# A change to a kernel

A Trainium2 kernel in raw Bass. Each change is traced through the code before it is run; then its result is given, and at the end why.

## The inputs

From the reference program:

~~~python
D_MODEL = 1024
BATCH = 1
SEQ = 256
DEPTH = 2
ROPE_THETA = 10000.0
NORM_EPS = 1e-6
NEG_INF = -1e30
TINY = 1e-30
D_FF = 2816
Q_BLOCK = 128
MLA_HEADS = 8
MLA_NOPE = 64
MLA_ROPE = 32
MLA_V = 64
MLA_Q_LORA = 256
MLA_KV_LORA = 128
GLA_HEADS = 4
GLA_DK = 64
GLA_DV = 128
GLA_GATE_RANK = 16
GLA_GATE_TAU = 16.0
GLA_CHUNK = 64
NSA_HEADS = 16
NSA_KV_GROUPS = 4
NSA_HEAD_DIM = 64
NSA_CMP_LEN = 32
NSA_CMP_STRIDE = 16
NSA_CMP_HIDDEN = 128
NSA_SEL_LEN = 64
NSA_TOP_N = 16
NSA_WINDOW = 512
NSA_Q_BLOCK = 64
NSA_FORCE_SCORE = 1e4
HY_SPLITS = (MLA_Q_LORA, MLA_KV_LORA, MLA_ROPE, GLA_HEADS * GLA_DK, GLA_HEADS * GLA_DK,
             GLA_HEADS * GLA_DV, GLA_GATE_RANK, GLA_HEADS * GLA_DV)
HY_IN = sum(HY_SPLITS)
HY_OUT = MLA_HEADS * MLA_V + GLA_HEADS * GLA_DV
NSA_KV_WIDTH = NSA_KV_GROUPS * NSA_HEAD_DIM
NSA_SPLITS = (NSA_HEADS * NSA_HEAD_DIM,) + (NSA_KV_WIDTH,) * 6 + (NSA_HEADS * 3,)
NSA_IN = sum(NSA_SPLITS)
NSA_OUT = NSA_HEADS * NSA_HEAD_DIM
H_NA = 4
def setup_inputs(seed=0):
    out = dict(first_inputs(seed))
    for name, value in second_inputs(seed + 1).items():
        if name != "x":
            out[name + "_2"] = value
    return out
def setup_inputs(seed=0):
    import zlib
    import numpy as np
    out = dict(_drawn_inputs(seed))
    spreads = {}
    factors = {'mla_q_norm': 8.0,
     'mla_kv_norm': 5.238,
     'gla_out_norm': 5.513,
     'nsa_pos_k': 8.0,
     'q_norm_g_2': 5.713,
     'k_norm_g_2': 5.696,
     'norm2_g_2': 3.517,
     'conv_b_2': 5.088,
     'rpb_2': 4.168}
    for name, (base, spread) in spreads.items():
        noise = np.random.default_rng([zlib.crc32(name.encode()), seed]).standard_normal(out[name].shape)
        drawn = base * np.exp(spread * noise) if base else spread * noise
        out[name] = jnp.asarray(drawn.astype(out[name].dtype))
    for name, factor in factors.items():
        out[name] = (out[name] * factor).astype(out[name].dtype)
    return out
~~~

## The kernel

This version passes the check below. Parts that the changes do not touch are left out, as marked.

~~~python
from contextlib import ExitStack
import numpy as np
import concourse.bass as bass
from concourse import mybir
F32 = mybir.dt.float32
F32R = mybir.dt.float32r
BF16 = mybir.dt.bfloat16
I32 = mybir.dt.int32
ALU = mybir.AluOpType
ACT = mybir.ActivationFunctionType
X_AXIS = mybir.AxisListType.X
P = 128
S = 256
NT = S // P
D = 1024
KD = D // P
# ... lines 17 to 21 left out
UNIT = 2048
S_BANKS = (0, 1, 6, 7)
T_BANKS = (2, 3)
NRAW = 3
NSPLIT = 3
HY_W = dict(cq=256, ckv=128, kr=32, gq=256, gk=256, gv=512, ga=16, gr=512)
HY_ORDER = ("gq", "gk", "ckv", "kr", "ga", "cq", "gv", "gr")
HY_GQ, HY_GK, HY_CKV, HY_KR, HY_GA, HY_CQ, HY_GV, HY_GR = (sum(HY_W[m] for m in HY_ORDER[:i]) for i in range(8))
HY_IN = sum(HY_W.values())
MLA_H, MLA_NOPE, MLA_ROPE, MLA_QK = 8, 64, 32, 96
GLA_H, GLA_DV, GLA_C, GLA_R = 4, 128, 64, 16
# ... lines 33 to 35 left out
NS_IN = sum(NS_W.values())
# ... lines 37 to 48 left out
SEC_KINDS = ((QC, 8, 0, 1, 384), (QD, 12, 8, 4, 384), (QA, 8, 20, 7, 256))
SEC_S, SEC_T, SEC_O = (4, 5), 6, 7
# ... lines 51 to 58 stand in the diff
FFN_NORM = [0, 2, 3, 5, 7, 9]
N_PAR = 26
OUT_UNITS = 4
_at, U = 0, {}
# ... lines 63 to 66 left out
    U[_name] = _at
    _at += _n
N_UNITS = _at
# ... lines 70 to 78 stand in the diff
                                       for n in (FT_GROUPS, FT_A, FT_D))
PROJ0 = {"hy": 0, "nsa": 8, "sec0": 19, "sec1": 29}
# ... lines 81 to 106 left out
        lo, hi = C[name]
# ... lines 108 to 137 left out
        one = tables(t, 500000.0, 16)[f]
# ... lines 139 to 142 left out
def build(nc, stream, consts, gains, conv, x, positions, pos_rows, cmp_w1, cmp_w2, final_gain, gla_gain,
          gla_a2, gla_ba, q_gain2, k_gain2, rpb2, out):
    ctx = ExitStack()
    with ctx:
        def sb(name, shape, dt=F32):
            return ctx.enter_context(nc.sbuf_tensor(name, shape, dt))
        def sem(name):
            return ctx.enter_context(nc.semaphore(name))
        bank = [ctx.enter_context(nc.psum_tensor(f"bank{i}", [P, 512], F32)) for i in range(8)]
        raw = sb("raw", [P, NRAW, UNIT])
        w_hi = sb("w_hi", [P, NSPLIT, UNIT], F32R)
        w_lo = sb("w_lo", [P, NSPLIT, UNIT], F32R)
        X = sb("X", [P, NT, D])
        xt_hi = sb("xt_hi", [P, KD, S], F32R)
        xt_lo = sb("xt_lo", [P, KD, S], F32R)
        proj = sb("proj", [P, NT, NS_IN])
        work = sb("work", [P, 2 * 2048])
        QT = sb("QT", [P, 16 * S])
        KT = sb("KT", [P, 12 * S])
        O = sb("O", [P, NT, D])
        prob = sb("prob", [P, 2048])
# ... lines 164 to 183 left out
        rsin = sb("rsin", [P, 3, 48])
        rcos = sb("rcos", [P, 3, 48])
        neg_half = sb("neg_half", [P, 56])
        ss = sb("ss", [P, 56])
        ms = sb("ms", [P, 56])
        rstd = sb("rstd", [P, 56])
        x_rstd = sb("x_rstd", [P, 11, NT])
# ... lines 191 to 196 left out
        sums = sb("sums", [P, 4, 2])
# ... lines 198 to 202 left out
        def const(name):
            return cst[:, C[name][0]:C[name][1]]
# ... lines 205 to 211 left out
        qk = QT[:, :].rearrange("p (h s) -> p h s", s=S)
        raw_in = [sem(f"raw_in{i}") for i in range(NRAW)]
        hi_done, lo_done = sem("hi_done"), sem("lo_done")
        hi_half, lo_half = sem("hi_half"), sem("lo_half")
        unit_used = sem("unit_used")
# ... lines 217 to 223 left out
        xt_ps, xth, xtl = sem("xt_ps"), sem("xth"), sem("xtl")
        actg_done, mul_done, hh_done, hl_done = sem("actg_done"), sem("mul_done"), sem("hh_done"), sem("hl_done")
        cv_mid, cv_left, cv_done = sem("cv_mid"), sem("cv_left"), sem("cv_done")
        fc_in, fg_done = sem("fc_in"), sem("fg_done")
        pj_evac = sem("pj_evac")
        ft_ready_d, ft_ready_p = sem("ft_ready_d"), sem("ft_ready_p")
        ft_ps, ft_a, ft_d = sem("ft_ps"), sem("ft_a"), sem("ft_d")
        s_done, nm_done, exp_done, t_done = sem("s_done"), sem("nm_done"), sem("exp_done"), sem("t_done")
        pt_evac, pv_done = sem("pt_evac"), sem("pv_done")
        p_scaled = sem("p_scaled")
# ... lines 234 to 241 stand in the diff
                "o", "ms", "rs", "sr", "ot", "sq"))
        c_w, c_dup, c_tp, c_m, c_h, c_b, c_hid, c_kc, c_kr, c_kt, c_kcT, c_s, c_sc, c_e, c_p, c_pt, c_pe, \
            c_gate, c_gt = (sem("c_" + n) for n in (
                "w", "dup", "tp", "m", "h", "b", "hid", "kc", "kr", "kt", "kcT", "s", "sc", "e", "p", "pt", "pe",
                "gate", "gt"))
        b_in = sem("b_in")
        e_sq, e_ms, e_rs, e_m, e_mr = (sem("e_" + n) for n in ("sq", "ms", "rs", "m", "mr"))
        o_part, o_added = sem("o_part"), sem("o_added")
# ... lines 250 to 258 left out
        def ffn_steps(eng, f, triple, aside=None):
# ... lines 260 to 273 left out
            return ccol[:, l, n, c:c + 1] if i is None else ccol[:, l, n, bass.ds(c, 1)]
# ... lines 275 to 281 stand in the diff
            c = (NS_VS, NS_VW)[br] + g * 64
# ... lines 283 to 306 left out
        o_sq = work[:, 1024:2048].rearrange("p (a s) -> p a s", s=S)
        def kind_of(place):
# ... lines 309 to 317 stand in the diff
            if stage == "nsa":
                return [([(lambda t, c=c: proj[:, t, c:c + P]) for c in NSA_TILES[2 * g:2 * g + 2]], P,
# ... lines 320 to 329 left out
        def nsa_keys(ps, g):
            lo, hi = 8 + 4 * (g - 4), 9 + 4 * (g - 4)
            return [(qk[r, k:k + 3:2, :], ps[rows, :].rearrange("p (h s) -> p h s", h=2))
                    for k, rows in ((lo, LOW), (hi, HIGH)) for r in (LOW, HIGH)]
        def gqa_keys_low(ps):
            return [(qk[LOW, 13:15, :], ps[LOW, S:2 * S].unsqueeze(1).to_broadcast([64, 2, S])),
                    (qk[LOW, 15, :], ps[HIGH, S:2 * S])]
        def gqa_keys_high(ps):
# ... lines 338 to 344 stand in the diff
            return 0.125 if stage == "nsa" and g < NS_H // 4 else 1.0
# ... lines 346 to 358 left out
        gla_kd, gla_za, gla_ln, gla_la, gla_kdt = (KT[:, i * 512:(i + 1) * 512] for i in range(5))
# ... lines 360 to 365 stand in the diff
        m_k = work[:, 2048:2048 + 1280].rearrange("p (g s) -> p g s", g=5)
        m_v = work[:, 0:1280].rearrange("p (g s) -> p g s", g=5)
# ... lines 368 to 384 left out
        def rope_heads(eng, lnk, view, off, half, cos_t, sin_t, tmp):
            n = view.shape[1]
            x1 = view[:, :, off:off + half]
            x2 = view[:, :, off + half:off + 2 * half]
            cos = cos_t.unsqueeze(1).to_broadcast([P, n, half])
            sin = sin_t.unsqueeze(1).to_broadcast([P, n, half])
            t1 = tmp[:, 0:n * half].rearrange("p (h d) -> p h d", h=n)
            t2 = tmp[:, n * half:2 * n * half].rearrange("p (h d) -> p h d", h=n)
            rotate(eng, lnk, x1, x2, cos, sin, t1, t2)
# ... lines 394 to 467 left out
        def _(pe):
# ... lines 469 to 480 left out
            def row_of_rstd(f):
                if f == 0:
                    pe.wait_ge(const_ready, 1)
                pe.wait_ge(diag_done, f + 1)
# ... lines 485 to 491 stand in the diff
                    dst = out_bank[:, t * 256:t * 256 + width]
                    for k in range(KD):
                        if first_turn is not None and t == 0:
                            pe.wait_ge(xtl, 8 * first_turn + k + 1)
                        tok = slice(t * P, (t + 1) * P)
                        cols = slice(k * 256, k * 256 + width)
# ... lines 498 to 504 stand in the diff
                for k in range(KD):
                    cols = slice(k * 256, k * 256 + 48)
# ... lines 507 to 509 left out
                ins.then_inc(unit_used, 1)
            def project(stage, u0, blocks, turn, after=None):
                p0 = PROJ0[stage]
                for c, width in enumerate(blocks):
                    if c >= 4:
                        pe.wait_ge(pj_evac, p0 + c - 3)
                    if stage == "nsa" and c == G_BLOCK:
                        gates(u0 + c, bank[c % 4][0:48, 0:S])
# ... lines 518 to 523 stand in the diff
            def mix_out(m):
                u0 = U[f"mix{m}"]
                turn = TURN[f"m{m}"]
                for c in range(OUT_UNITS):
                    u = u0 + c
                    pe.wait_ge(lo_done, u + 1)
                    sl = u % 3
# ... lines 531 to 597 left out
            def feature_major(stage, lo=0, hi=None):
                a0, d0 = FT_A0[stage], FT_D0[stage]
                for g, (srcs, rows, _) in list(enumerate(ft_groups(stage)))[lo:hi]:
                    before = ft_before(stage, g)
                    if before is not None:
                        if before % 2 == 0:
                            pe.wait_ge(ft_a, a0 + before // 2 + 1)
                        else:
                            pe.wait_ge(ft_d, d0 + before // 2 + 1)
                    for n, src in enumerate(srcs):
# ... lines 608 to 614 stand in the diff
                        return
# ... lines 616 to 639 left out
                def values(m):
                    if m < 0:
# ... lines 642 to 647 stand in the diff
                    ob = bank[4 + pair % 2]
                    if stage == "nsa" and br == 0:
# ... lines 650 to 663 left out
                                          stop=last).then_inc(pv_done, 1)
# ... lines 665 to 670 stand in the diff
            def sec_mixer(l):
# ... lines 672 to 869 left out
            def hybrid_step(c):
# ... lines 871 to 881 left out
                if c == 4:
                    pe.wait_ge(g_ev, 2)
                    for t in range(NT):
                        ins = pe.matmul(bank[7][:, t * 256:(t + 1) * 256], gla_aT[0:GLA_R + 1, t * P:(t + 1) * P],
# ... lines 886 to 898 stand in the diff
                        for t in range(NT):
                            ins = pe.transpose(bank[4][:, (a * 2 + t) * P:(a * 2 + t + 1) * P],
                                               proj[:, t, HY_CQ + a * P:HY_CQ + (a + 1) * P], ident)
                    ins.then_inc(mla_tp, 1)
# ... lines 903 to 908 stand in the diff
                    for t in range(NT):
                        for h in range(GLA_H):
# ... lines 911 to 916 left out
                    for t in range(NT):
                        for a in range(2):
# ... lines 919 to 929 stand in the diff
                            cols = slice(k * 768 + c0, k * 768 + c0 + n)
                            o = bank[UQ_BANKS[t][c0 // 512]][:, 0:n]
# ... lines 932 to 942 stand in the diff
                    for a in range(2):
                        ins = pe.matmul(bank[GLA_KV_BANKS[c]][:, a * 256:(a + 1) * 256],
# ... lines 945 to 952 stand in the diff
                st = gla_st.rearrange("p (a c v) -> p a c v", a=2, c=4)
                for t in range(NT):
# ... lines 955 to 983 stand in the diff
                        for t in range(NT):
                            c = 512 + (2 * b + kk) * P
# ... lines 986 to 998 stand in the diff
# ... lines 999 to 1057 left out
            norm(0)
# ... lines 1059 to 1064 stand in the diff
            norm(2)
# ... lines 1066 to 1070 left out
            pe.wait_ge(pj_evac, PROJ0["nsa"] + len(NSA_BLOCKS))
            wait_ft("nsa")
# ... lines 1073 to 1082 left out
        def _(act):
# ... lines 1084 to 1088 left out
            def split(u, i=None):
                if u >= N_UNITS:
                    return
                sl = u % NSPLIT
# ... lines 1093 to 1099 stand in the diff
                    if r:
# ... lines 1101 to 1103 left out
                    act.activation(squared[:, t, half], X[:, t, half], ACT.Square,
                                   accum_out=ss[:, q:q + 1]).then_inc(sq_done, 1)
# ... lines 1106 to 1129 left out
            def project(stage, u0, blocks, after=None, before=None):
                for c, width in enumerate(blocks):
                    if before:
                        before(c)
                    split(u0 + c + NSPLIT)
                    act.wait_ge(unit_used, u0 + c + 1)
                    if stage == "nsa" and c == G_BLOCK:
                        act.activation(gate_t, bank[c % 4][0:48, 0:S], ACT.Copy).then_inc(pj_evac, 1)
                        continue
                    r, at = {"hy": 1, "nsa": 4}[stage], sum(blocks[:c])
                    if c == 0:
                        act.wait_ge(rstd_done, r + 1)
                    for t in range(NT):
                        ins = act.activation(proj[:, t, at:at + width], bank[c % 4][:, t * 256:t * 256 + width], ACT.Copy,
                                             scale=x_rstd[:, r, t:t + 1])
                    ins.then_inc(pj_evac, 1)
                    if after:
                        after(c)
# ... lines 1148 to 1306 left out
            def feature_major(stage, lo=0, hi=None):
                g0 = FT_G0[stage]
                for g, (srcs, rows, dst) in list(enumerate(ft_groups(stage)))[lo:hi]:
                    if g % 2:
# ... lines 1311 to 1320 stand in the diff
                        ins.then_inc(ft_a, 1)
# ... lines 1322 to 1328 stand in the diff
                    act.wait_ge(nm_done, j0 + i + 1)
                    if i >= 4:
                        act.wait_ge(t_done, j0 + i - 3)
                    for qt in range(NT):
                        n = ncols(job, qt)
                        act.activation(p_of(i, qt, 0, n), bank[S_BANKS[i % 4]][:, qt * S:qt * S + n], ACT.Exp,
                                       bias=negmax[:, i % 4, qt:qt + 1],
                                       accum_out=sums[:, i % 4, qt:qt + 1]).then_inc(exp_done, 1)
                def evac(i):
                    act.wait_ge(t_done, j0 + i + 1)
                    if i >= 2:
                        act.wait_ge(pv_done, j0 + i - 1)
                    n = P * len(pt_blocks(jobs[i]))
                    act.activation(pts_of(i, 0, n), bank[T_BANKS[i % 2]][:, 0:n], ACT.Copy).then_inc(pt_evac, 1)
                for m in range(n_duos(stage) + 2):
# ... lines 1344 to 1349 stand in the diff
                    pair_out(stage, pair_done(stage, m - 2))
            def hybrid_step(c):
                if c == 3:
                    act.wait_ge(g_tp, 1)
                    act.activation(gla_q, bank[4][:, :], ACT.Copy, scale=0.125).then_inc(g_ev, 1)
                    act.wait_ge(g_tp, 3)
                    act.wait_ge(g_evd, 1)
                    act.activation(gla_aT[0:GLA_R, :], bank[6][0:GLA_R, 0:S], ACT.Copy).then_inc(g_ev, 1)
# ... lines 1358 to 1403 left out
            def pair_out(stage, pair):
# ... lines 1405 to 1407 left out
                act.activation(xt_hi[:, pair + (4 if stage == "mla" else 0), :], bank[4 + pair % 2][:, 0:S],
                               ACT.Copy).then_inc(xth, 1)
# ... lines 1410 to 1412 left out
            act.wait_ge(rope_arg, 1)
# ... lines 1414 to 1449 stand in the diff
            norm(3)
# ... lines 1451 to 1463 left out
        def _(dve):
# ... lines 1465 to 1469 left out
            def split(u, i=None):
                if u >= N_UNITS:
# ... lines 1472 to 1479 stand in the diff
                dve.wait_ge(sq_done, 4 * r + 4)
                link(dve.tensor_scalar(ms[:, 0:NT], ss[:, 0:4:2], 1.0 / D, EPS, ALU.mult, ALU.add))
# ... lines 1482 to 1521 left out
            def project(u0, blocks, after=None, before=None):
                for c in range(len(blocks)):
                    if before:
                        before(c)
                    split(u0 + c + NSPLIT)
                    if after:
                        after(c)
# ... lines 1529 to 1733 left out
            def feature_major(stage, lo=0, hi=None):
                g0 = FT_G0[stage]
                for g, (srcs, rows, dst) in list(enumerate(ft_groups(stage)))[lo:hi]:
                    if g % 2 == 0:
                        continue
                    dve.wait_ge(ft_ps, g0 + g + 1)
                    if stage == "nsa" and g == 5:
                        for to, src in nsa_keys(bank[ft_bank(stage, g)], g):
                            ins = dve.tensor_copy(to, src)
                        ins.then_inc(ft_d, 1)
# ... lines 1744 to 1750 stand in the diff
                        return
# ... lines 1752 to 1764 left out
                def scale(i):
# ... lines 1766 to 1776 left out
                            ins = dve.tensor_scalar(v, v, rsum[:, i % 4, qt:qt + 1], None, ALU.mult)
# ... lines 1778 to 1786 stand in the diff
                for m in (n_duos(stage) - 2, n_duos(stage) - 1):
                    lo_part(pair_done(stage, m))
            def hybrid_step(c):
                if c == 2:
                    dve.wait_ge(pj_evac, 1)
# ... lines 1792 to 1808 left out
                if c == 6:
# ... lines 1810 to 1817 left out
                    dve.tensor_tensor(chunks(gla_d), b4, last, ALU.subtract).then_inc(g_d, 1)
# ... lines 1819 to 1822 left out
                    for half in range(2):
                        dst = qz[:, :, half:4:2, half * 64:half * 64 + 64]
# ... lines 1825 to 1831 stand in the diff
                        ins = dve.tensor_tensor(gla_am[:, e * 512:(e + 1) * 512].rearrange("p (h i) -> p h i", h=4),
                                                bank[4 + e][:, :].rearrange("p (h i) -> p h i", h=4), tri, ALU.mult)
                    ins.then_inc(g_am, 1)
            def nsa_step(c):
                p0 = PROJ0["nsa"]
                if c == 1:
                    dve.wait_ge(pj_evac, p0 + 1)
# ... lines 1839 to 1927 left out
            dve.tensor_copy(na_mask_b[:, :], const("na_mask"))
# ... lines 1929 to 1935 stand in the diff
# ... lines 1936 to 1938 left out
                for a in range(2):
                    for hh in range(2):
                        r = slice(64 * hh, 64 * hh + 64)
                        kv = bank[GLA_KV_BANKS[c]][r, a * 256 + hh * P:a * 256 + (hh + 1) * P]
                        if c == 0:
                            ins = dve.tensor_copy(st[r, a, 1, :], kv)
                        else:
# ... lines 1946 to 1976 stand in the diff
            norm(3)
# ... lines 1978 to 1994 left out
        def _(pool):
# ... lines 1996 to 2019 left out
            pool.wait_ge(pj_evac, 3)
            pool.wait_ge(rope_tab, 2)
            for t in range(NT):
                v = proj[:, t, HY_KR:HY_KR + 32].rearrange("p (h d) -> p h d", h=1)
# ... lines 2024 to 2035 stand in the diff
                    for k in range(KD):
                        pool.dma_start(f_col[:, k:k + 1], final_gain[k * P:(k + 1) * P].unsqueeze(1)).then_inc(fc_in, 16)
# ... lines 2038 to 2041 left out
            pool.wait_ge(pj_evac, p0 + 2)
# ... lines 2043 to 2081 left out
        u0 = U[f"ffn{f}"]
# ... lines 2083 to 2087 left out
    def project(u0, w, blocks):
        for c, n in enumerate(blocks):
            columns(u0 + c, w, sum(blocks[:c]), n)
    def reorder(w, widths, order):
        at = dict(zip(widths, np.cumsum([0] + list(widths.values()))))
# ... lines 2093 to 2128 left out
def kernel(**inputs):
# ... lines 2130 to 2133 left out
    for name, v in _lay_out({k: np.asarray(v) for k, v in inputs.items()}).items():
        v = np.ascontiguousarray(v)
        arrays[f"in_{name}"] = v
        args.append(nc.dram_tensor(f"in_{name}", v.shape, mybir.dt.from_np(v.dtype), kind="ExternalInput").ap())
    args.append(nc.dram_tensor("out_0", (1, S, D), F32, kind="ExternalOutput").ap())
# ... lines 2139 to 2141 left out
~~~

## The check

Each version is built for the chip and then run in the instruction-level simulator with its race detector on. The run must end, and the outputs must be finite and agree with the reference within bounds. A version can fail by a data race, a semaphore race, a deadlock, NaN or inf, wrong values, a read of memory that it has not written, or a refusal by the build. The simulator fills memory that was never written with NaN and refuses most reads of bytes that still belong to an earlier tile.

## Change 1, to the kernel above

~~~diff
--- before.py
+++ after.py
@@ -51,8 +51,9 @@
 GRID = 64
 HY_BLOCKS = [256, 256, 176] + [256] * 5
 NSA_BLOCKS = [256] * 6 + [48] + [256] * 4
-GLA_KV_BANKS = (4, 5, 2)
-UQ_BANKS = ((0, 1), (3, 6))
+GLA_KV_BANKS = (4, 5, 7)
+GLA_O_BANKS = (4, 5)
+UQ_BANKS = ((0, 1), (2, 6))
 G_BLOCK = 6
 SEC_BLOCKS = [256] * 10
 FFN_UNITS = 3 * STEPS
@@ -70,9 +71,9 @@
 TURN = {n: q for q, n in enumerate(["n0", "n1", "m0", "n2", "n3", "n4", "m1", "n5",
                                     "n6", "m2", "n7", "n8", "m3", "n9"])}
 JOB0 = {"mla": 0, "nsa": 8, "sec0": 40, "sec1": 56}
-FT_GROUPS = {"mla": 9, "nsa": 6, "sec0": 7, "sec1": 7}
-FT_A = {"mla": 5, "nsa": 3, "sec0": 7, "sec1": 7}
-FT_D = {"mla": 4, "nsa": 3, "sec0": 1, "sec1": 1}
+FT_GROUPS = {"mla": 5, "nsa": 6, "sec0": 7, "sec1": 7}
+FT_A = {"mla": 3, "nsa": 3, "sec0": 7, "sec1": 7}
+FT_D = {"mla": 2, "nsa": 3, "sec0": 1, "sec1": 1}
 FT_G0, FT_A0, FT_D0 = {}, {}, {}
 for _s in FT_GROUPS:
     FT_G0[_s], FT_A0[_s], FT_D0[_s] = (sum(n[m] for m in FT_GROUPS if list(FT_GROUPS).index(m) < list(FT_GROUPS).index(_s))
@@ -234,8 +235,9 @@
         o_copied, o_sum = sem("o_copied"), sem("o_sum")
         dve_own, act_own, pool_own = sem("dve_own"), sem("act_own"), sem("pool_own")
         const_ready, rope_arg, rope_tab = sem("const_ready"), sem("rope_arg"), sem("rope_tab")
-        mla_sq, mla_ms, mla_rs, mla_cn, mla_tp, mla_ch, mla_cl, mla_q, mla_kv, mla_up = (
-            sem("mla_" + n) for n in ("sq", "ms", "rs", "cn", "tp", "ch", "cl", "q", "kv", "up"))
+        uq_ps, mla_kd, g_oup = sem("uq_ps"), sem("mla_kd"), sem("g_oup")
+        mla_sq, mla_ms, mla_rs, mla_cn, mla_tp, mla_ch, mla_cl, mla_q, mla_kv, mla_up, mla_kt = (
+            sem("mla_" + n) for n in ("sq", "ms", "rs", "cn", "tp", "ch", "cl", "q", "kv", "up", "kt"))
         g_tp, g_ev, g_evd, g_z, g_ln, g_la, g_b, g_bt, g_d, g_e, g_qk, g_a, g_am, g_kt, g_kd, g_kv, g_st, g_o, \
             g_ms, g_rs, g_sr, g_ot, g_sq = (sem("g_" + n) for n in (
                 "tp", "ev", "evd", "z", "ln", "la", "b", "bt", "d", "e", "qk", "a", "am", "kt", "kd", "kv", "st",
@@ -275,7 +277,7 @@
         LOW, HIGH, BOTH = slice(0, 64), slice(64, 128), slice(0, MLA_QK)
         heads = {}
         heads["mla"] = [dict(q=h, k=8 + h, rows=BOTH, causal=True,
-                             v=lambda kt, h=h: work[:, 2048 + kt * 1024 + h * 128 + 64:2048 + kt * 1024 + h * 128 + 128])
+                             v=lambda kt, h=h: O[:, kt, h * 64:(h + 1) * 64])
                         for h in range(MLA_H)]
         def nsa_job(p, br, e):
             g = p // 2
@@ -309,9 +311,7 @@
             return 0 if place < 3 else 1 if place < 6 else 2
         def ft_groups(stage):
             if stage == "mla":
-                gs = [([(lambda t, h=h: work[:, 2048 + t * 1024 + h * 128:2048 + t * 1024 + h * 128 + 64])
-                        for h in (2 * g, 2 * g + 1)], 64, qk[0:64, 8 + 2 * g:10 + 2 * g, :]) for g in range(4)]
-                gs.append(([lambda t: proj[:, t, HY_KR - 64:HY_KR + 32]], 96, None))
+                gs = [([lambda t: proj[:, t, HY_KR - 64:HY_KR + 32]], 96, None)]
                 gs += [([(lambda t, h=h: prob[:, t * 768 + h * 96:t * 768 + h * 96 + 96])
                          for h in (2 * g, 2 * g + 1)], 96, qk[0:96, 2 * g:2 * g + 2, :]) for g in range(4)]
                 return gs
@@ -338,7 +338,9 @@
             return [(qk[HIGH, 14:16, :], ps[HIGH, S:2 * S].unsqueeze(1).to_broadcast([64, 2, S])),
                     (qk[HIGH, 13, :], ps[LOW, S:2 * S])]
         def ft_bank(stage, g):
-            return g % 4 if stage != "nsa" else 4 + g % 4 if g < 4 else 4 + g % 2
+            if stage == "mla":
+                return (6, 0, 1, 2, 3)[g]
+            return 4 + g % 4 if g < 4 else 4 + g % 2
         def ft_before(stage, g):
             return max((q for q in range(g) if ft_bank(stage, q) == ft_bank(stage, g)), default=None)
         def ft_scale(stage, g):
@@ -360,6 +362,12 @@
         gla_aT = KT[:, 2560:2816]
         gla_qz, gla_am, gla_st, gla_sr = (work[:, i * 1024:(i + 1) * 1024] for i in range(4))
         ct_hi, ct_lo = (h[:, :, :].rearrange("p b (a s) -> p (b a) s", s=S) for h in (h_hi, h_lo))
+        def unit_halves(u, dst, *srcs):
+            sl = u % NSPLIT
+            if u == U["ukv"]:
+                return [dst[:, sl, 0:1024].rearrange("p (b h d) -> p h b d", b=2, d=64)] +                        [a[:, sl, 0:1024].rearrange("p (h b d) -> p h b d", b=2, d=64) for a in srcs]
+            n = 1536 if u == U["uq"] else UNIT
+            return [a[:, sl, 0:n] for a in (dst,) + srcs]
         def chunks(ap):
             return ap.rearrange("p (a c i) -> p a c i", a=2, c=4)
         dup = work[:, 0:2048].rearrange("p (m t g e d) -> p m t g e d", m=2, t=2, g=4, e=2)
@@ -485,7 +493,7 @@
                 for t in range(NT):
                     ins = pe.matmul(bank[7][:, t * P:(t + 1) * P], const("ones"), rstd_diag[:, t, :], start=True, stop=True)
                 ins.then_inc(row_ps, 1)
-            def token_major(u, name, width, out_bank, first_turn):
+            def token_major(u, name, width, out_bank, first_turn, between=None, units=1):
                 pe.wait_ge(lo_done, u + 1)
                 sl = u % 3
                 for t in range(NT):
@@ -498,7 +506,9 @@
                         pe.matmul(dst, xt_hi[:, k, tok], w_hi[:, sl, cols], start=(k == 0), stop=False)
                         pe.matmul(dst, xt_hi[:, k, tok], w_lo[:, sl, cols], start=False, stop=False)
                         ins = pe.matmul(dst, xt_lo[:, k, tok], w_hi[:, sl, cols], start=False, stop=(k == KD - 1))
-                ins.then_inc(unit_used, 1)
+                    if between and t == 0:
+                        between()
+                ins.then_inc(unit_used, units)
             def gates(u, dst):
                 pe.wait_ge(lo_done, u + 1)
                 sl = u % NSPLIT
@@ -518,6 +528,9 @@
                         continue
                     if stage == "nsa" and c == G_BLOCK + 4:
                         pe.wait_ge(c_gate, 1)
+                    if stage == "hy" and c == 7:
+                        token_major(u0 + c, stage, width, bank[c % 4], None, chunk_products, 2)
+                        continue
                     token_major(u0 + c, stage, width, bank[c % 4], turn if c == 0 else None)
                     if after:
                         after(c)
@@ -608,7 +621,7 @@
                         for t in range(NT):
                             ins = pe.transpose(bank[ft_bank(stage, g)][0:rows, (2 * n + t) * P:(2 * n + t + 1) * P], src(t), ident)
                     ins.then_inc(ft_ps, 1)
-            def attention(stage):
+            def attention(stage, aside=None):
                 jobs, j0 = heads[stage], JOB0[stage]
                 def scores(m):
                     if m >= n_duos(stage):
@@ -642,6 +655,8 @@
                         return
                     per = JOBS_PER_PAIR[stage] // 2
                     pair, br = m // per, m % per
+                    if stage == "mla" and m == 0:
+                        pe.wait_ge(xtl, 8 * TURN["m0"] + 4)
                     if br == 0 and pair >= 2:
                         pe.wait_ge(xtl, 8 * TURN["m0" if stage == "mla" else "m1"] + (4 if stage == "mla" else 0)
                                    + pair - 1)
@@ -665,6 +680,8 @@
                 scores(0)
                 for m in range(n_duos(stage)):
                     scores(m + 1)
+                    if aside and m == 0:
+                        aside()
                     turn_p(m)
                     values(m - 1)
                 values(n_duos(stage) - 1)
@@ -886,13 +903,6 @@
                                         a2[:, :], start=True, stop=True)
                     ins.then_inc(g_z, 1)
                 if c == 5:
-                    pe.wait_ge(g_la, 1)
-                    for a in range(2):
-                        for t in range(NT):
-                            ins = pe.matmul(bank[6][:, (a * 2 + t) * P:(a * 2 + t + 1) * P],
-                                            gla_la[:, t * 256 + a * P:t * 256 + (a + 1) * P], const("block_tri"),
-                                            start=True, stop=True)
-                    ins.then_inc(g_b, 1)
                     pe.wait_ge(mla_cn, 4)
                     pe.wait_ge(g_evd, 3)
                     for a in range(2):
@@ -903,6 +913,13 @@
                     for t in range(NT):
                         ins = pe.transpose(bank[5][:, t * P:(t + 1) * P], proj[:, t, HY_CKV:HY_CKV + P], ident)
                     ins.then_inc(mla_tp, 1)
+                    pe.wait_ge(g_la, 1)
+                    for a in range(2):
+                        for t in range(NT):
+                            ins = pe.matmul(bank[6][:, (a * 2 + t) * P:(a * 2 + t + 1) * P],
+                                            gla_la[:, t * 256 + a * P:t * 256 + (a + 1) * P], const("block_tri"),
+                                            start=True, stop=True)
+                    ins.then_inc(g_b, 1)
                 if c == 6:
                     pe.wait_ge(g_qk, 2)
                     pe.wait_ge(mla_cl, 3)
@@ -919,11 +936,15 @@
                             ins = pe.transpose(bank[6][:, (t * 2 + a) * P:(t * 2 + a + 1) * P],
                                                gla_kd[:, a * S + t * P:a * S + (t + 1) * P], ident)
                     ins.then_inc(g_kt, 1)
+                    queries_up()
             def queries_up():
                 u = U["uq"]
                 pe.wait_ge(lo_done, u + 1)
                 sl = u % 3
                 for t in range(NT):
+                    pe.wait_ge(pj_evac, 6 + t)
+                    if t == 1:
+                        pe.wait_ge(g_kd, 1)
                     tok = slice(t * P, (t + 1) * P)
                     for c0, n in ((0, 512), (512, 256)):
                         for k in range(2):
@@ -932,11 +953,10 @@
                             pe.matmul(o, ct_hi[:, k, tok], w_hi[:, sl, cols], start=(k == 0), stop=False)
                             pe.matmul(o, ct_hi[:, k, tok], w_lo[:, sl, cols], start=False, stop=False)
                             ins = pe.matmul(o, ct_lo[:, k, tok], w_hi[:, sl, cols], start=False, stop=(k == 1))
-                ins.then_inc(unit_used, 1)
-            def gla():
+                    ins.then_inc(uq_ps, 1)
+            def chunk_products():
                 pe.wait_ge(g_kd, 1)
                 pe.wait_ge(g_am, 1)
-                pe.wait_ge(pj_evac, 7)
                 for c in range(3):
                     r = slice(64 * (c % 2), 64 * (c % 2) + 64)
                     t = c // 2
@@ -945,8 +965,28 @@
                                         gla_kdt[r, (t * 2 + a) * P:(t * 2 + a + 1) * P],
                                         proj[r, t, HY_GV + a * 256:HY_GV + (a + 1) * 256], start=True, stop=True)
                     ins.then_inc(g_kv, 1)
+                pe.wait_ge(mla_q, 4)
+                feature_major("mla", 0, 1)
+            def keys_values_up():
+                u = U["ukv"]
+                pe.wait_ge(lo_done, u + 1)
+                sl = u % 3
+                for g in range(4):
+                    o = bank[g // 2][:, g % 2 * S:(g % 2 + 1) * S]
+                    two = slice(g * P, (g + 1) * P)
+                    pe.matmul(o, w_hi[:, sl, two], ct_hi[:, 2, :], start=True, stop=False)
+                    pe.matmul(o, w_lo[:, sl, two], ct_hi[:, 2, :], start=False, stop=False)
+                    ins = pe.matmul(o, w_hi[:, sl, two], ct_lo[:, 2, :], start=False, stop=True)
+                ins.then_inc(mla_kt, 1)
                 pe.wait_ge(pj_evac, 8)
-                queries_up()
+                for t in range(NT):
+                    tok = slice(t * P, (t + 1) * P)
+                    o = bank[2 + t][:, :]
+                    pe.matmul(o, ct_hi[:, 2, tok], w_hi[:, sl, 512:1024], start=True, stop=False)
+                    pe.matmul(o, ct_hi[:, 2, tok], w_lo[:, sl, 512:1024], start=False, stop=False)
+                    ins = pe.matmul(o, ct_lo[:, 2, tok], w_hi[:, sl, 512:1024], start=False, stop=True)
+                ins.then_inc(unit_used, 1)
+            def gla():
                 pe.wait_ge(g_qk, 3)
                 pe.wait_ge(g_st, 3)
                 qz = gla_qz.rearrange("p (a c i) -> p a c i", a=2, c=4)
@@ -955,29 +995,15 @@
                     for h in range(GLA_H):
                         r = slice(64 * (h % 2), 64 * (h % 2) + 64)
                         a = h // 2
-                        dst = bank[(7, 4)[h % 2]][:, (2 * t + a) * P:(2 * t + a + 1) * P]
+                        dst = bank[GLA_O_BANKS[t]][:, h * P:(h + 1) * P]
                         n = 4 * (h % 2) + 2 * t + a
                         pe.matmul(dst, gla_am[:, n * P:(n + 1) * P],
                                   proj[:, t, HY_GV + h * P:HY_GV + (h + 1) * P], start=True, stop=False)
                         cs = [c for c in (2 * t, 2 * t + 1) if c > 0]
                         for c in cs:
                             ins = pe.matmul(dst, qz[r, a, c, :], st[r, a, c, :], start=False, stop=(c == cs[-1]))
-                ins.then_inc(g_o, 1)
-            def mla():
-                pe.wait_ge(mla_q, 4)
-                u = U["ukv"]
-                pe.wait_ge(lo_done, u + 1)
-                sl = u % 3
-                for t in range(NT):
-                    tok = slice(t * P, (t + 1) * P)
-                    for half in range(2):
-                        cols = slice(half * 512, half * 512 + 512)
-                        o = bank[2 * t + half][:, :]
-                        pe.matmul(o, ct_hi[:, 2, tok], w_hi[:, sl, cols], start=True, stop=False)
-                        pe.matmul(o, ct_hi[:, 2, tok], w_lo[:, sl, cols], start=False, stop=False)
-                        ins = pe.matmul(o, ct_lo[:, 2, tok], w_hi[:, sl, cols], start=False, stop=True)
-                ins.then_inc(unit_used, 1)
-                pe.wait_ge(mla_q, 4)
+                    ins.then_inc(g_o, 1)
+            def gla_out_tiles():
                 pe.wait_ge(mla_up, 1)
                 for b in range(2):
                     for kk in range(2):
@@ -986,13 +1012,14 @@
                             ins = pe.transpose(bank[4 + b][:, (kk * 2 + t) * P:(kk * 2 + t + 1) * P],
                                                O[:, t, c:c + P], ident)
                     ins.then_inc(g_ot, 1)
+            def mla():
                 pe.wait_ge(mla_kv, 4)
+                pe.wait_ge(mla_kd, 2)
                 pe.wait_ge(ft_ready_d, 1)
                 pe.wait_ge(ft_ready_p, 1)
-                feature_major("mla")
+                feature_major("mla", 1)
                 wait_ft("mla")
-                pe.wait_ge(xtl, 8 * TURN["m0"] + 4)
-                attention("mla")
+                attention("mla", gla_out_tiles)
             def nsa_step(c):
                 if c == 3:
                     pe.wait_ge(c_dup, 2)
@@ -1059,6 +1086,7 @@
             ffn(0)
             norm(1)
             project("hy", U["hy_in"], HY_BLOCKS, TURN["n1"], hybrid_step)
+            keys_values_up()
             gla()
             mla()
             mix_out(0)
@@ -1093,7 +1121,8 @@
                 act.wait_ge(raw_in[sl], on(16 * (u // NRAW + 1), 32, i))
                 if u >= NSPLIT:
                     act.wait_ge(unit_used, on(u - NSPLIT + 1, 6, i))
-                act.activation(w_hi[:, sl, :], raw[:, sl, :], ACT.Copy).then_inc(hi_done, 1)
+                to, src = unit_halves(u, w_hi, raw)
+                act.activation(to, src, ACT.Copy).then_inc(hi_done, 1)
             def squares(r, t):
                 for q in (2 * t, 2 * t + 1):
                     half = slice(q % 2 * 512, q % 2 * 512 + 512)
@@ -1311,10 +1340,8 @@
                         continue
                     act.wait_ge(ft_ps, g0 + g + 1)
                     if dst is None:
-                        src = bank[ft_bank(stage, g)][64:96, 0:S]
-                        for h in range(MLA_H):
-                            ins = act.activation(qk[64:96, 8 + h, :], src, ACT.Copy)
-                        ins.then_inc(ft_a, 1)
+                        src = bank[ft_bank(stage, g)][64:96, 0:S].unsqueeze(1).to_broadcast([32, MLA_H, S])
+                        act.activation(qk[64:96, 8:16, :], src, ACT.Copy).then_inc(ft_a, 1)
                     elif stage == "nsa" and g == 4:
                         for to, src in nsa_keys(bank[ft_bank(stage, g)], g):
                             ins = act.activation(to, src, ACT.Copy)
@@ -1322,7 +1349,7 @@
                     else:
                         src = bank[ft_bank(stage, g)][0:rows, :].rearrange("p (h s) -> p h s", h=2)
                         act.activation(dst, src, ACT.Copy, scale=ft_scale(stage, g)).then_inc(ft_a, 1)
-            def attention(stage):
+            def attention(stage, aside=None):
                 jobs, j0 = heads[stage], JOB0[stage]
                 def exponentials(i):
                     job = jobs[i]
@@ -1344,6 +1371,8 @@
                     if m < n_duos(stage):
                         exponentials(2 * m)
                         exponentials(2 * m + 1)
+                    if aside and m == 0:
+                        aside()
                     if 1 <= m <= n_duos(stage):
                         evac(2 * m - 2)
                         evac(2 * m - 1)
@@ -1414,36 +1443,45 @@
             act.activation(rsin[:, :, :], red[:, :, :], ACT.Sin).then_inc(rope_tab, 1)
             act.activation(rcos[:, :, :], tmp48[:, :, :], ACT.Sin).then_inc(rope_tab, 1)
             norm(1)
-            project("hy", U["hy_in"], HY_BLOCKS, hybrid_step)
-            act.wait_ge(pj_evac, 8)
-            act.wait_ge(g_kd, 1)
-            act.activation(gla_sr.rearrange("p (t n) -> p t n", t=2), proj[:, :, HY_GR:HY_GR + 512],
-                           ACT.Silu).then_inc(g_sr, 1)
-            act.wait_ge(unit_used, U["uq"] + 1)
+            project("hy", U["hy_in"], HY_BLOCKS[:-1], hybrid_step)
             for t in range(NT):
+                act.wait_ge(uq_ps, t + 1)
                 for c0, n in ((0, 512), (512, 256)):
                     act.activation(prob[:, t * 768 + c0:t * 768 + c0 + n], bank[UQ_BANKS[t][c0 // 512]][:, 0:n], ACT.Copy,
                                    scale=float(MLA_QK) ** -0.5).then_inc(mla_q, 1)
-            act.wait_ge(g_o, 1)
+            feature_major("mla", 0, 1)
+            act.wait_ge(unit_used, U["hy_in"] + 8)
             for t in range(NT):
+                ins = act.activation(proj[:, t, HY_GR + 256:HY_GR + 512], bank[3][:, t * 256:(t + 1) * 256], ACT.Copy,
+                                     scale=x_rstd[:, 1, t:t + 1])
+            ins.then_inc(pj_evac, 1)
+            act.wait_ge(pj_evac, 8)
+            act.activation(gla_sr.rearrange("p (t n) -> p t n", t=2), proj[:, :, HY_GR:HY_GR + 512],
+                           ACT.Silu).then_inc(g_sr, 1)
+            act.wait_ge(mla_kt, 1)
+            for b in range(2):
+                act.activation(qk[0:64, 8 + 4 * b:12 + 4 * b:2, :], bank[b][0:64, :].rearrange("p (h s) -> p h s", h=2),
+                               ACT.Copy).then_inc(mla_kv, 1)
+            act.wait_ge(unit_used, U["ukv"] + 1)
+            for t in range(NT):
+                act.activation(O[:, t, 0:512], bank[2 + t][:, :], ACT.Copy).then_inc(mla_kv, 1)
+            for t in range(NT):
+                act.wait_ge(g_o, t + 1)
                 for h in range(GLA_H):
-                    src = bank[(7, 4)[h % 2]][:, (2 * t + h // 2) * P:(2 * t + h // 2 + 1) * P]
-                    act.activation(QT[:, 0:P], src, ACT.Square, accum_out=ss[:, 16 + t * 4 + h:17 + t * 4 + h]).then_inc(g_sq, 1)
+                    src = bank[GLA_O_BANKS[t]][:, h * P:(h + 1) * P]
+                    act.activation(KT[:, 2816:2944], src, ACT.Square, accum_out=ss[:, 16 + t * 4 + h:17 + t * 4 + h]).then_inc(g_sq, 1)
                     act.wait_ge(g_sq, 4 * t + h + 1)
+                if t == 0:
+                    split(U["hy_in"] + 7 + NSPLIT)
+            feature_major("mla", 1)
             split(U["uq"] + NSPLIT)
-            split(U["ukv"] + NSPLIT)
-            act.wait_ge(unit_used, U["ukv"] + 1)
-            act.wait_ge(mla_up, 1)
-            for t in range(NT):
-                for half in range(2):
-                    act.activation(work[:, 2048 + t * 1024 + half * 512:2048 + t * 1024 + half * 512 + 512],
-                                   bank[2 * t + half][:, :], ACT.Copy).then_inc(mla_kv, 1)
-            for k in range(4):
-                act.wait_ge(g_ot, k // 2 + 1)
-                act.activation(xt_hi[:, k, :], bank[4 + k // 2][:, (k % 2) * S:(k % 2 + 1) * S],
-                               ACT.Copy).then_inc(xth, 1)
-            feature_major("mla")
-            attention("mla")
+            def gla_out_hi():
+                for k in range(4):
+                    act.wait_ge(g_ot, k // 2 + 1)
+                    act.activation(xt_hi[:, k, :], bank[4 + k // 2][:, (k % 2) * S:(k % 2 + 1) * S],
+                                   ACT.Copy).then_inc(xth, 1)
+                split(U["ukv"] + NSPLIT)
+            attention("mla", gla_out_hi)
             mix_out(0)
             norm(2)
             ffn(1)
@@ -1472,8 +1510,9 @@
                     return
                 sl = u % NSPLIT
                 dve.wait_ge(hi_done, on(u + 1, 6, i))
-                dve.tensor_tensor(w_lo[:, sl, :], raw[:, sl, :], w_hi[:, sl, :].bitcast(F32),
-                                  ALU.subtract).then_inc(lo_done, 1)
+                to, src = unit_halves(u, w_lo, raw)
+                hi, _ = unit_halves(u, w_hi, raw)
+                dve.tensor_tensor(to, src, hi.bitcast(F32), ALU.subtract).then_inc(lo_done, 1)
             def mean_squares(lo, n, scale):
                 return dve.tensor_scalar(ms[:, lo:lo + n], ss[:, lo:lo + n], scale, EPS, ALU.mult, ALU.add)
             def mean(r):
@@ -1744,7 +1783,7 @@
                         continue
                     src = bank[ft_bank(stage, g)][0:rows, :].rearrange("p (h s) -> p h s", h=2)
                     dve.tensor_scalar(dst, src, ft_scale(stage, g), None, ALU.mult).then_inc(ft_d, 1)
-            def attention(stage):
+            def attention(stage, early=None, aside=None):
                 jobs, j0 = heads[stage], JOB0[stage]
                 def maxima(i):
                     if i >= len(jobs):
@@ -1778,9 +1817,13 @@
                     ins.then_inc(p_scaled, 1)
                 maxima(0)
                 maxima(1)
+                if early:
+                    early()
                 for m in range(n_duos(stage)):
                     scale(2 * m)
                     scale(2 * m + 1)
+                    if aside and m == 0:
+                        aside()
                     maxima(2 * m + 2)
                     maxima(2 * m + 3)
                     lo_part(pair_done(stage, m - 2))
@@ -1825,7 +1868,6 @@
                         ins = dve.tensor_tensor(dst, chunks(gla_q)[:, :, half:4:2, :], chunks(gla_eb)[:, :, half:4:2, :],
                                                 ALU.mult)
                     ins.then_inc(g_qk, 1)
-                if c == 7:
                     dve.wait_ge(g_a, 1)
                     tri = const("block_tri").unsqueeze(1).to_broadcast([P, 4, P])
                     for e in range(2):
@@ -1929,7 +1971,11 @@
             dve.tensor_copy(causal_b[:, :], const("causal")).then_inc(const_ready, 1)
             ffn(0)
             norm(1)
-            project(U["hy_in"], HY_BLOCKS, None, hybrid_step)
+            project(U["hy_in"], HY_BLOCKS[:-1], None, hybrid_step)
+            dve.wait_ge(mla_q, 2)
+            v = prob[:, 0:768].rearrange("p (h d) -> p h d", h=MLA_H)
+            rope_heads(dve, link, v, MLA_NOPE, 16, rcos[:, 0, 0:16], rsin[:, 0, 0:16], KT[:, 1536:2048])
+            dve.sem_inc(ft_ready_d, 1)
             st = gla_st.rearrange("p (a c v) -> p a c v", a=2, c=4)
             eb = chunks(gla_eb)
             for c in range(3):
@@ -1946,31 +1992,34 @@
                             ins = dve.scalar_tensor_tensor(st[r, a, c + 1, :], st[r, a, c, :], eb[r, a, c, 63:64], kv,
                                                            ALU.mult, ALU.add)
                 ins.then_inc(g_st, 1)
+            dve.wait_ge(mla_kt, 1)
+            for b in range(2):
+                dve.tensor_copy(qk[0:64, 9 + 4 * b:12 + 4 * b:2, :],
+                                bank[b][64:128, :].rearrange("p (h s) -> p h s", h=2)).then_inc(mla_kd, 1)
             dve.wait_ge(g_sr, 1)
             sr8 = gla_sr.rearrange("p (h d) -> p h d", d=P)
             link(dve.tensor_tensor(sr8, sr8, gla_row[:, :].unsqueeze(1).to_broadcast([P, 8, P]), ALU.mult))
+            split(U["hy_in"] + 7 + NSPLIT)
             dve.wait_ge(g_sq, 8)
             mean_squares(16, 8, 1.0 / GLA_DV).then_inc(g_ms, 1)
-            dve.wait_ge(g_rs, 1)
-            for t in range(NT):
-                for h in range(GLA_H):
-                    src = bank[(7, 4)[h % 2]][:, (2 * t + h // 2) * P:(2 * t + h // 2 + 1) * P]
-                    n = 4 * t + h
-                    ins = dve.scalar_tensor_tensor(O[:, t, 512 + h * P:512 + (h + 1) * P], src, rstd[:, 16 + n:17 + n],
-                                                   gla_sr[:, n * P:(n + 1) * P], ALU.mult, ALU.mult)
-            ins.then_inc(mla_up, 1)
-            split(U["uq"] + NSPLIT)
-            dve.wait_ge(mla_q, 2)
-            v = prob[:, 0:768].rearrange("p (h d) -> p h d", h=MLA_H)
-            rope_heads(dve, link, v, MLA_NOPE, 16, rcos[:, 0, 0:16], rsin[:, 0, 0:16], QT[:, 2048:2560])
-            dve.sem_inc(ft_ready_d, 1)
-            split(U["ukv"] + NSPLIT)
-            for k in range(4):
-                dve.wait_ge(xth, 8 * TURN["m0"] + 2 * (k // 2) + 2)
-                dve.tensor_tensor(xt_lo[:, k, :], bank[4 + k // 2][:, (k % 2) * S:(k % 2 + 1) * S],
-                                  xt_hi[:, k, :].bitcast(F32), ALU.subtract).then_inc(xtl, 1)
-            feature_major("mla")
-            attention("mla")
+            feature_major("mla", 1)
+            def gla_outputs():
+                dve.wait_ge(g_rs, 1)
+                for t in range(NT):
+                    for h in range(GLA_H):
+                        src = bank[GLA_O_BANKS[t]][:, h * P:(h + 1) * P]
+                        n = 4 * t + h
+                        ins = dve.scalar_tensor_tensor(O[:, t, 512 + h * P:512 + (h + 1) * P], src, rstd[:, 16 + n:17 + n],
+                                                       gla_sr[:, n * P:(n + 1) * P], ALU.mult, ALU.mult)
+                ins.then_inc(mla_up, 1)
+                split(U["uq"] + NSPLIT)
+            def gla_out_lo():
+                for k in range(4):
+                    dve.wait_ge(xth, 8 * TURN["m0"] + 2 * (k // 2) + 2)
+                    dve.tensor_tensor(xt_lo[:, k, :], bank[4 + k // 2][:, (k % 2) * S:(k % 2 + 1) * S],
+                                      xt_hi[:, k, :].bitcast(F32), ALU.subtract).then_inc(xtl, 1)
+                split(U["ukv"] + NSPLIT)
+            attention("mla", gla_outputs, gla_out_lo)
             mix_out(0)
             norm(2)
             ffn(1)
@@ -2024,12 +2073,12 @@
                 rope_heads(pool, link, v, 0, 16, rcos[:, t, 0:16], rsin[:, t, 0:16], small[:, 2, :])
             pool.wait_ge(mla_ms, 1)
             inv_sqrt(8, 4).then_inc(mla_rs, 1)
+            pool.wait_ge(mla_q, 4)
+            v = prob[:, 768:1536].rearrange("p (h d) -> p h d", h=MLA_H)
+            rope_heads(pool, link, v, MLA_NOPE, 16, rcos[:, 1, 0:16], rsin[:, 1, 0:16], KT[:, 1024:1536])
+            pool.sem_inc(ft_ready_p, 1)
             pool.wait_ge(g_ms, 1)
             inv_sqrt(16, 8).then_inc(g_rs, 1)
-            pool.wait_ge(mla_q, 4)
-            v = prob[:, 768:1536].rearrange("p (h d) -> p h d", h=MLA_H)
-            rope_heads(pool, link, v, MLA_NOPE, 16, rcos[:, 1, 0:16], rsin[:, 1, 0:16], QT[:, 2560:3072])
-            pool.sem_inc(ft_ready_p, 1)
             for r in (2, 3, 4):
                 norm(r)
                 if r == 3:
~~~

### Trace

1. The diff in order.
- `GLA_KV_BANKS` (4,5,2) becomes (4,5,7). `GLA_O_BANKS` (4,5) is new. `UQ_BANKS` becomes ((0,1),(2,6)).
- MLA feature groups go 9→5 (`FT_A` 3, `FT_D` 2); `ft_bank` for MLA is (6,0,1,2,3).
- New semaphores `uq_ps`, `mla_kd`, `mla_kt` (and unused `g_oup`).
- MLA values move from `work` to `O[:, kt, h*64:...]`.
- `unit_halves` reorders unit `ukv` and shortens `uq` to 1536.
- PE: block c=7 runs `chunk_products` between its halves and adds 2 to `unit_used`; c=5 is reordered; `queries_up` joins c=6; `keys_values_up` is new; `g_o` counts 2; `gla_out_tiles` moves into attention.
- ACT, DVE and Pool: matching reorders, with scratch moved from QT to KT.

2. `unit_halves`. Source `(h b d)` is 8×2×64, destination `(b h d)`, both viewed `p h b d`. Keys of head h land at h*64, values at 512+h*64. DVE takes `to` and `hi` in the destination layout and `src` in raw layout, so the subtraction pairs equal elements. Each operand has three free dims. `uq` reads columns up to 768+768=1536, all written.

3. Units, with hy_in = u. Does `uq` before block 7 break the used-count? After c=6, `unit_used` is u+7. `queries_up` increments nothing there, and c=7 adds 2, giving u+9; `ukv` gives u+10. The split of u+10 reuses block 7's slot and waits u+8, first met at u+9. The split of u+11 reuses `uq`'s slot and waits u+9. The split of u+12 waits u+10. `uq` itself (u+8) is split at c=5, `ukv` at c=6, both inside `HY_BLOCKS[:-1]`. The slots are ordered by completion of PE matmuls.

4. `queries_up`. t=0 writes banks 0,1 after `pj_evac` 6 (blocks 4 and 5 evacuated). t=1 writes 2,6 after `pj_evac` 7 (block 6) and `g_kd` 1 (bank 6 transposes). The producer of `g_kd` is in left-out lines. PE must already have issued `g_kt`, which it has. ACT no longer runs `hybrid_step(7)`; the DVE body for 7 moved to 6, and whether ACT had a body for 7 is not printed.

5. Could DVE's new wait on `g_a` at c=6 close a cycle? PE issues those products after `g_qk` 2 and `mla_cl` 3. The DVE wait sits after the last printed instruction of the old c=6 body, so everything that body gave is already given. No printed cycle.

6. `chunk_products`. Block 7's first half is complete in bank 3 before it. PE waits `g_am` 1 (DVE has read banks 4,5) and writes 4,5,7. Bank 7 last held `g_z`; PE has since waited `g_la`, which follows from it. The second half restarts bank 3's other columns; the first half's finished data stays, since the Trainium skill's PSUM page says a start clears bits and not data.

7. `feature_major("mla", 0, 1)` is earlier and no longer follows `ft_ready_p`. Who orders the read of `proj[..., HY_KR-64:HY_KR+32]` after Pool's rotation? Pool rotates with `link`, then issues `inv_sqrt(8, 4).then_inc(mla_rs, 1)`. The normalised latent, counted by `mla_cn`, needs those roots, and PE waits `mla_cn` 4 at c=5. The chain holds if the left-out multiply waits `mla_rs`, as its operand requires. Bank 6 is free through `mla_q` 4. ACT writes `qk[64:96, 8:16, :]` from a broadcast of 32 partitions starting at 64, a legal read.

8. That write touches QT columns 2048:4096 while DVE may still read `gla_eb` for the state. Where `gla_eb` lies is left out. Similarly, `prob` is now written before `g_am`, and `gla_q` is not placed in print. These stay open. DVE's temporary KT 1536:2048 is `gla_la`, read by PE for `g_b` before `uq_ps`; Pool's 1024:1536 is `gla_ln`, consumed to make `g_la`. The `KT[:, 2816:2944]` scratch fits in 3072 columns and lies past `gla_aT`.

9. `keys_values_up`. Keys: g=0,1 go to bank 0, g=2,3 to bank 1; rows 0:64 hold the even head and 64:128 the odd head. ACT fills indices 8,10 then 12,14; DVE fills 9,11 then 13,15. All eight heads are covered once. ACT and DVE may read one bank together, but on partitions 0–63 and 64–127; the Trainium skill's PSUM page measures different quadrants as clean. Values wait `pj_evac` 8 for bank 3, and bank 2 is free by `mla_q` 4. ACT reads banks 2,3 after `ukv`'s `unit_used`. `mla_kv` reaches 2+2=4 and `mla_kd` 2, as PE waits.

10. `gla()`. The state is read after `g_st` 3, which also frees banks 4,5,7. Formerly even and odd heads used different banks; now `bank[GLA_O_BANKS[t]]` takes both. Heads 0 and 1 use `qz[r,...]` on rows 0–63 and 64–127. Is this the row-tile collision that the Trainium skill's PSUM page warns of? The issue sequence for t=0 is full-K `gla_am`, low rows, full-K `gla_am`, high rows. A full-row matmul stands between any two different 64-row tiles, and the old code already mixed a full one with a high one in bank 4. Direct adjacency of low and high does not occur, even at t=1, where both c values of a head share rows. Overlap is not shown, though this is the narrowest margin.

11. ACT squares t=0 from bank 4 after `g_o` 1 while PE writes bank 5: separate banks. Eight `g_sq` increments let DVE form `g_ms`; Pool forms `g_rs` after its rotation, which needs only `mla_q` 4. ACT's split of u+10 precedes DVE's need of it, and neither waits on the other in a circle.

12. Attention. PE issues scores 0 and 1 into banks 0,1,6,7; features were drained by `wait_ft`, bank 7 by `g_st`. DVE runs maxima 0,1, then `gla_outputs`, giving `mla_up`; its split of u+11 follows ACT's, placed before attention. PE then transposes into 4,5. ACT does exponentials 0,1 before waiting `g_ot`; DVE's `scale` needs only those, and then waits `xth` +2 or +4, so each bank's ACT reads are over. PE `values(0)` waits `xtl` +4 before overwriting bank 4. No cycle appears. `gla_sr` in `work` 3072:4096 is read during early attention; the old values lived in that span through attention, so attention scratch is elsewhere.

13. `ft_bank` for non-MLA, non-NSA stages now yields 4–7. The sec counts 7+1 for 7 groups do not fit `feature_major`'s parity split, and the printed calls are only MLA.

14. No certain fault was found. Open: aliases of `gla_eb` and `gla_q`, and the row tiles sharing banks 4,5. The riskiest access whose order can be followed is the early rotary-key transpose, closed by `pe.wait_ge(mla_cn, 4)` behind `mla_rs`. The forecast is that the version passes, with a race the main alternative.

Verdict before the run: it passes the check (chance of passing: 69 in 100).

### Result

The version failed with a data race.

~~~text
PsumBankConflict: PSUM bank conflict (core 0): PE WRITE(bank4) and the earlier PE WRITE(bank4) both use PSUM bank 4, partitions 0-31, and nothing orders them: the earlier instruction is PE instruction #1824 and engine PE is only synchronized with PE instructions through #1804. PSUM collision: two Tensor Engine matmuls from different row tiles (stationary operands at SBUF partitions 0 and 64, tiling mode 64x128) write the same PSUM bank quadrant (partitions 0-127 and 0-127) without ordering. The PE array runs different row tiles of one tiling mode concurrently; on trn2 this is NRT error 1004 (PSUM_COLLISION) at 4 or more fp32 columns per matmul and silently wrong sums at 1-2 columns.
Prior Instruction I-1348 :  PE Matmult out=[dt.float32@bank4_set:[[512, 128], [1, 128]]] in=[dt.float32@work_set+2176:[[4096, 64], [1, 128]], dt.float32@work_set+128:[[4096, 64], [1, 128]]] start_tensor_calc=False stop_tensor_calc=True tile_size=(64, 128) tile_position=(0, 0) 
Current Instruction I-1350 :  PE Matmult out=[dt.float32@bank4_set+128:[[512, 128], [1, 128]]] in=[dt.float32@work_set+264320:[[4096, 64], [1, 128]], dt.float32@work_set+262272:[[4096, 64], [1, 128]]] start_tensor_calc=False stop_tensor_calc=True tile_size=(64, 128) tile_position=(64, 0) 
~~~

## Trying a fix

The message names two PE writes to bank4. The earlier, I-1348 (#1824), has stationary rows at partition 0 and columns 0:128: head 0's qz/st product in gla() for t=0, c=1. The current one, I-1350, has rows at partition 64 and columns 128:256: head 1's. The full-row gla_am product between them is no wait, so step 10's argument from adjacency fails. The change's `dst = bank[GLA_O_BANKS[t]]...` set this off; t=1 repeats it in bank 5. A repair must give each row tile its own bank. Banks 0, 1, 6, 7 take scores before gla_outputs reads, and 2, 3 hold values, so 4 and 5 must be indexed by h % 2. Both readers must follow, and ACT must wait for both g_o counts, since t=1 then writes the banks it reads.

~~~diff
--- before.py
+++ after.py
@@ -996,5 +996,5 @@
                         r = slice(64 * (h % 2), 64 * (h % 2) + 64)
                         a = h // 2
-                        dst = bank[GLA_O_BANKS[t]][:, h * P:(h + 1) * P]
+                        dst = bank[GLA_O_BANKS[h % 2]][:, (2 * t + a) * P:(2 * t + a + 1) * P]
                         n = 4 * (h % 2) + 2 * t + a
                         pe.matmul(dst, gla_am[:, n * P:(n + 1) * P],
@@ -1467,7 +1467,7 @@
                 act.activation(O[:, t, 0:512], bank[2 + t][:, :], ACT.Copy).then_inc(mla_kv, 1)
             for t in range(NT):
-                act.wait_ge(g_o, t + 1)
+                act.wait_ge(g_o, NT)
                 for h in range(GLA_H):
-                    src = bank[GLA_O_BANKS[t]][:, h * P:(h + 1) * P]
+                    src = bank[GLA_O_BANKS[h % 2]][:, (2 * t + h // 2) * P:(2 * t + h // 2 + 1) * P]
                     act.activation(KT[:, 2816:2944], src, ACT.Square, accum_out=ss[:, 16 + t * 4 + h:17 + t * 4 + h]).then_inc(g_sq, 1)
                     act.wait_ge(g_sq, 4 * t + h + 1)
@@ -2008,5 +2008,5 @@
                 for t in range(NT):
                     for h in range(GLA_H):
-                        src = bank[GLA_O_BANKS[t]][:, h * P:(h + 1) * P]
+                        src = bank[GLA_O_BANKS[h % 2]][:, (2 * t + h // 2) * P:(2 * t + h // 2 + 1) * P]
                         n = 4 * t + h
                         ins = dve.scalar_tensor_tensor(O[:, t, 512 + h * P:512 + (h + 1) * P], src, rstd[:, 16 + n:17 + n],
~~~

Bank 4 receives only low-row state products and bank 5 only high-row ones, as the passing version kept them apart in 7 and 4. Four 128-column outputs fill each bank. ACT waits for g_o 2, which PE reaches from g_qk and g_st alone, so no cycle arises. DVE reads behind all eight g_sq counts. The remaining risk is a fault later in the run, such as an alias in left-out lines or the altered ft_bank for the sec stages. Chance of passing: 80 in 100.

The patched version passed the check.

The run confirms the split by `h % 2` with both readers moved; the patched version was not run on a chip. It cures the fault and gives up the overlap of step 11, ACT squaring t=0 while PE writes t=1. "A repair must give each row tile its own bank" is too strong: a semaphore wait between the heads would also order them. "From g_qk and g_st alone" omits PE's earlier waits, such as `pj_evac` 8.

## Why change 1 failed

The rule, in message and PSUM page alike, is that different row tiles of one tiling mode may not write one bank quadrant unordered; disjoint columns do not help. Before the change, `bank[(7, 4)[h % 2]]` kept low and high rows in separate banks. The checker gave the full-K matmul no ordering credit. The PSUM page has such tiles collide when their writes meet; no run on a chip here shows whether the full-K matmul between the two keeps them apart.

The trace in hindsight. Step 10 reached the right loop, banks and rows, then closed on "Overlap is not shown". Its issue sequence is correct. The unchecked assumption was that an intervening full-K matmul counts as ordering, where the PSUM page asks software to ensure synchronization.

Its comparison with the old code was true as stated but did not support the conclusion: within this loop the old code never mixed low with high rows in a bank, and the diff removed that protection. Step 10 itself called this the narrowest margin, and step 14 left the shared banks open, yet step 14 named the rotary transpose the riskiest access whose order can be followed and forecast a pass; that ranking was wrong. The aliases left open in steps 8 and 14 were not reported in the patched version's run.

To carry over. When a change regroups matmul outputs over PSUM banks, list the stationary row range of every matmul per bank quadrant. Different row tiles of one tiling mode that write there need a semaphore wait or an explicit drain between them, or separate banks; an intervening full-K matmul does not satisfy this checker.
